# A change to a kernel

A Trainium2 kernel in raw Bass. Each change is traced through the code before it is run; then its result is given, and at the end why.

## The inputs

From the reference program:

~~~python
D_MODEL = 1024
BATCH = 1
SEQ = 512
DEPTH = 2
N_MIXERS = 2
N_MLA_LAYERS = (DEPTH + 1) // 2
N_DIFF_LAYERS = DEPTH // 2
MLA_NOPE = 128
MLA_ROPE = 64
MLA_V = 128
MLA_HEADS = D_MODEL // MLA_V
MLA_Q_LORA = 384
MLA_KV_LORA = 256
MLA_ROPE_THETA = 10000.0
DIFF_HEAD_DIM = 64
DIFF_HEADS = D_MODEL // (2 * DIFF_HEAD_DIM)
DIFF_ROT_DIM = DIFF_HEAD_DIM // 4
ROPE_THETA = 500000.0
D_FF = 4 * D_MODEL
Q_BLOCK = 128
DEEPNORM_ALPHA = (2 * DEPTH) ** 0.25
DEEPNORM_BETA = (8 * DEPTH) ** -0.25
LN_EPS = 1e-5
RMS_EPS = 1e-6
CHUNK = 64
FOX_HEADS = 8
FOX_HEAD_DIM = D_MODEL // FOX_HEADS
RET_HEADS = 4
RET_QK_DIM = D_MODEL // RET_HEADS
RET_V_DIM = 2 * D_MODEL // RET_HEADS
D_FF_2 = -(-8 * D_MODEL // (3 * 256)) * 256
ROPE_BASE = 10000.0
EPS = 1e-6
N_FOX_LAYERS = (DEPTH + 1) // 2
N_RET_LAYERS = DEPTH // 2
_drawn_inputs = setup_inputs
def setup_inputs(seed=0):
    out = dict(first_inputs(seed))
    for name, value in second_inputs(seed + 1).items():
        if name != "x":
            out[name + "_2"] = value
    return out
def setup_inputs(seed=0):
    import zlib
    import numpy as np
    out = dict(_drawn_inputs(seed))
    spreads = {}
    factors = {'mla_q_norm': 8.0,
     'mla_kv_norm': 8.0,
     'diff_lambda_q2': 8.0,
     'diff_subln': 5.651,
     'final_norm_2': 23.687,
     'norm_ffn_2': 2.692,
     'norm_mix_2': 2.89}
    for name, (base, spread) in spreads.items():
        noise = np.random.default_rng([zlib.crc32(name.encode()), seed]).standard_normal(out[name].shape)
        drawn = base * np.exp(spread * noise) if base else spread * noise
        out[name] = __import__('jax').numpy.asarray(drawn.astype(out[name].dtype))
    for name, factor in factors.items():
        out[name] = (out[name] * factor).astype(out[name].dtype)
    return out
~~~

## The kernel

This version passes the check below. Parts that the changes do not touch are left out, as marked.

~~~python
import math
from contextlib import ExitStack
import concourse.bass as bass
import numpy as np
from concourse import mybir
F32 = mybir.dt.float32
F32R = mybir.dt.float32r
I32 = mybir.dt.int32
ACT = mybir.ActivationFunctionType
ALU = mybir.AluOpType
AX = mybir.AxisListType.X
P = 128
T = 512
TT = T // P
D = 1024
KC = D // P
PAIRS = 4
NOPE, ROPE, MV = 128, 64, 128
# ... lines 19 to 23 left out
RH, RDK, RDV = 4, 256, 512
# ... lines 25 to 47 left out
def score_tiles(t):
    tiles = []
    for bank, places in DIFF_SCORES if t == "diff" else PLAIN_SCORES:
        end = len(tiles) + len(places)
        tiles += [(q, n, bank, at, end) for q, n, at in places]
    return tiles
def query_tiles(t):
    counts = {}
    for n, (q, *_) in enumerate(score_tiles(t)):
        counts[q] = n + 1
    return sorted(counts.items(), key=lambda x: x[1])
LAST_BANKS = (4, 5, 6, 7, 0, 1, 2, 3)
def output_banks(t, p):
    if p == PAIRS - 1:
        return LAST_BANKS
# ... lines 63 to 65 left out
TAIL = [(0, n) for n in range(4)] + [(1, n) for n in range(4)] + [(0, n) for n in range(4, 8)] + [(1, n) for n in range(4, 8)]
TAIL_BANK = {x: (4, 5, 6, 7, 0, 1, 2, 3, 0, 1, 2, 3, 0, 1, 2, 3)[n] for n, x in enumerate(TAIL)}
TAIL_COUNT = {x: n + 1 for n, x in enumerate(TAIL)}
def tiles_complete(groups):
    return [KC * (groups - 2) + TAIL_COUNT[1, 2 * tile + 1] for tile in range(TT)]
def rows_complete(groups):
# ... lines 72 to 77 stand in the diff
    return 3 if head == HEADS - 1 else 7
def query_bank(t, p, j):
    if t == "mla":
        return (5, 4)[j] if p == 0 else 5
    return (0, 1)[j] if p == 0 else (5, 6)[j]
# ... lines 83 to 86 left out
def value_bank(t, p, half):
    if t == "mla":
        return (2, 3)[half] if p == 0 else (6, 5)[half]
    return (7, 5)[half] if p == 0 else (5, 6)[half]
def rotated_bank(p):
    return 1 if p == 0 else 5
def along(i, counts):
    counts = list(counts)
# ... lines 95 to 97 left out
    step = counts[1] - counts[0]
    assert counts == [counts[0] + step * n for n in range(len(counts))] and counts[0] > 0
    return i * step + counts[0] if step else counts[0]
def plan():
    units, blocks = [], []
    def unit(name, dmas=1):
        units.append((name, dmas))
    def done(name, *parts):
        blocks.extend((name, x) for x in parts)
# ... lines 107 to 134 left out
    def swiglu(t):
        for g in range(G2 + 1):
            if g < G2:
                unit(f"{t}.g{g}"), done(f"{t}.g{g}", 0, 1)
                unit(f"{t}.u{g}"), done(f"{t}.u{g}", 0, 1)
            if g:
                unit(f"{t}.d{g - 1}")
            if 0 < g < G2 - 1:
                done(f"{t}.d{g - 1}", *range(KC))
# ... lines 144 to 149 left out
    for h in range(RH + 1):
        if h < RH:
            for x in "qk":
                unit(f"ret.{x}{h}"), done(f"ret.{x}{h}", 0, 1)
            for x in "vg":
                for part in range(2):
# ... lines 156 to 162 stand in the diff
NU = len(UNITS)
INDEX = {name: n for n, (name, _) in enumerate(UNITS)}
BLOCK = {b: n + 1 for n, b in enumerate(BLOCKS)}
UNIT_DONE = {}
for (_name, _), _n in BLOCK.items():
    UNIT_DONE[_name] = max(_n, UNIT_DONE.get(_name, 0))
LANDED, _sum = [], [0, 0]
for _n, (_name, _dmas) in enumerate(UNITS):
# ... lines 171 to 173 left out
ONCE_PER_HEAD = {"q_in": HEADS, "k_in": HEADS, "o_hi": HEADS, "o_lo": HEADS, "row_rec": TT * HEADS, "values": HEADS,
                 "turned": 3 * HEADS, "turned_in": 3 * HEADS, "probs": TT * HEADS, "v_in": TT * PAIRS, "acc": KC * PAIRS}
SHARED = [
    ("layernorm", ("ln0", "ln1", "ln2", "ln3"),
     {"mean": TT, "centered": TT, "sq": TT, "std": TT, "rstd": TT, "done": TT}),
    ("input", ("mla", "ffn0", "diff", "ffn1", "fox", "sw0", "ret", "sw1"), {"h_hi": KC, "h_lo": KC}),
    ("input", ("ffn0", "diff", "ffn1", "fox", "sw0", "ret", "sw1"), {"h_turned": KC}),
    ("rms", ("fox", "sw0", "ret", "sw1", "out"), {"sq": TT, "std": TT, "rstd": TT, "normed": TT}),
    ("relu_mlp", ("ffn0", "ffn1"), {"relu": 2 * G1, "squared": 2 * G1, "a_hi": 2 * G1, "a_lo": 2 * G1, "acc": KC * G1}),
    ("swiglu", ("sw0", "sw1"), {"silu": 2 * G2, "prod": 2 * G2, "a_hi": 2 * G2, "a_lo": 2 * G2, "acc": KC * G2}),
# ... lines 184 to 199 left out
def after(names, by=1):
    return [UNITS[INDEX[n] + by][0] for n in names]
# ... lines 202 to 204 left out
def memory(nc, ctx, dram):
    def sb(name, shape, dt=F32):
        return ctx.enter_context(nc.sbuf_tensor(name, shape, dt))
# ... lines 208 to 214 left out
    def upto(name, n):
        return sem(name), n + COUNTED.get(name, (name, 0))[1]
    m.sem, m.upto = sem, upto
    m.bank = [ctx.enter_context(nc.psum_tensor(f"bank{n}", [P, 512], F32)) for n in range(8)]
# ... lines 219 to 221 left out
    m.act_hi, m.act_lo = sb("act_hi", [P, 7, T], F32R), sb("act_lo", [P, 7, T], F32R)
    tok = sb("tokbuf", [P, KC * T])
    m.sq = tok[:, :].rearrange("p (k t) -> p k t", k=KC)
    m.normed = tok[:, 0:2 * D].rearrange("p (t d) -> p t d", t=2)
# ... lines 226 to 231 left out
    def view(at, n, a=None):
# ... lines 233 to 269 left out
    at = ROWS[name][0] + n
    return m.cols[:, at:at + 1]
def weight(m, names, width, kc):
    s = slot(names)
    return tuple(w[:, s, 0:width].rearrange("p (k n) -> p k n", k=kc) for w in (m.w_hi, m.w_lo))
def sp_program(m, sp):
    d, s = m.dram, m.sem
    def raw(names, at, width, kc=None):
# ... lines 278 to 286 left out
    def rows(w, first, n, c0=0, c1=D):
# ... lines 288 to 300 left out
    for name, (at, n) in ROWS.items():
# ... lines 302 to 398 left out
    def beside_sw1():
        sp.wait_ge(*m.upto("sw1_normed", TT))
# ... lines 401 to 405 left out
    def ret_head(hs, i=None):
        at = (lambda first, width: along(i, [first + width * h for h in hs]) if i is not None else first + width * hs[0])
# ... lines 408 to 414 left out
    def ret_out(hs, i=None):
        for half in range(2):
            names = [f"ret.o{half}{h}" for h in hs]
            first = i * 4 if i is not None else 4 * hs[0]
# ... lines 419 to 425 left out
    for name, part, first in (("v10", 1, 2 * D), ("g00", 0, 4 * D), ("g10", 1, 4 * D)):
# ... lines 427 to 455 left out
def pe_weights(m, pe, names, i=None):
    pe.wait_ge(*m.upto("w_lo_ready", along(i, [INDEX[n] + 1 for n in names])))
def pe_features(m, out, w, c0, x, kc):
    mm = m.nc.tensor.matmul
    for k in range(kc):
        hi, lo = w[0][:, k, c0:c0 + P], w[1][:, k, c0:c0 + P]
        mm(out, hi, x[0][:, k, :], start=k == 0, stop=False)
        mm(out, hi, x[1][:, k, :], start=False, stop=False)
        last = mm(out, lo, x[0][:, k, :], start=False, stop=k == kc - 1)
    last.then_inc(m.sem("blocks_done"), 1)
def pe_tokens(m, out, w, x, kc, t, n=256, c0=0):
    mm = m.nc.tensor.matmul
    for k in range(kc):
        hi, lo = x[0][:, k, t * P:(t + 1) * P], x[1][:, k, t * P:(t + 1) * P]
        mm(out, hi, w[0][:, k, c0:c0 + n], start=k == 0, stop=False)
        mm(out, hi, w[1][:, k, c0:c0 + n], start=False, stop=False)
        last = mm(out, lo, w[0][:, k, c0:c0 + n], start=False, stop=k == kc - 1)
    return last
def pe_first_blocks(m, pe, t, blocks):
    mm = m.nc.tensor.matmul
# ... lines 476 to 480 left out
    for k in range(KC):
        pe.wait_ge(*m.upto(f"{t}_h_lo", k + 1))
        for out, w, c0 in blocks:
            last = mm(out, w[0][:, k, c0:c0 + P], m.h_lo[:, k, :], start=False, stop=k == KC - 1)
            if k == KC - 1:
                last.then_inc(m.sem("blocks_done"), 1)
def pe_input_turn(m, pe, t, made, source, half):
    s, b, nc = m.sem, m.bank, m.nc
    pe.wait_ge(*m.upto(made, 2 * half + 2))
    if half:
        pe.wait_ge(*m.upto(f"{t}_h_lo", 4))
    for j in range(4):
        for k in (2 * j, 2 * j + 1):
            for tile in (2 * half, 2 * half + 1):
                at = 256 * (k % 2) + P * (tile % 2)
                last = nc.tensor.transpose(b[4 + j][:, at:at + P], source(tile)[:, k * P:(k + 1) * P], m.ident)
        last.then_inc(s(f"{t}_h_turned"), 1)
def pe_input(m, pe, t, made, source, added, count, unit, turned=False):
    s, b, nc = m.sem, m.bank, m.nc
    mm = nc.tensor.matmul
    for half in range(2):
        if half or not turned:
            pe_input_turn(m, pe, t, made, source, half)
        pe_weights(m, pe, [unit])
        pe.wait_ge(*m.upto(added, count - 2))
        w, cols = weight(m, [unit], 2048, KC), slice(256 * half, 256 * half + 256)
        for j in range(2):
            for k in range(KC):
                if j == 0 and k % 2 == 0:
                    pe.wait_ge(*m.upto(f"{t}_h_hi", 4 * half + k // 2 + 1))
                    pe.wait_ge(*m.upto(f"{t}_h_lo", 4 * half + k // 2 + 1))
                hi, lo = w[0][:, k, j * P:(j + 1) * P], w[1][:, k, j * P:(j + 1) * P]
                mm(b[j][:, cols], hi, m.h_hi[:, k, cols], start=k == 0, stop=False)
                mm(b[j][:, cols], hi, m.h_lo[:, k, cols], start=False, stop=False)
                last = mm(b[j][:, cols], lo, m.h_hi[:, k, cols], start=False, stop=k == KC - 1)
            if half:
                last.then_inc(s("blocks_done"), 1)
def pe_last_groups(m, pe, t, groups, beside):
    names = [f"{t}.d{groups - 2}", f"{t}.d{groups - 1}"]
    base = KC * (groups - 2)
    for which, n in TAIL:
        at = 2 * ((groups - 2 + which) % 2)
# ... lines 523 to 531 left out
        pe_tokens(m, m.bank[TAIL_BANK[which, n]][:, :], weight(m, [names[which]], 2048, 2),
                  (m.act_hi[:, at:at + 2, :], m.act_lo[:, at:at + 2, :]), 2, n // 2, 512, 512 * (n % 2)).then_inc(m.sem("blocks_done"), 1)
# ... lines 534 to 539 left out
        last = m.nc.tensor.matmul(out[:, t:t + 1], squares[:, t * P:(t + 1) * P], m.ones[:, 0:1], start=True, stop=True)
# ... lines 541 to 543 left out
        last = m.nc.tensor.matmul(out[:, t * P:(t + 1) * P], m.ones[:, :], m.diag[:, t, :], start=True, stop=True)
    return last
def pe_start(m, pe):
# ... lines 547 to 566 left out
    for n, (first, summed) in enumerate(((0, 1), (2, 3))):
        pe.wait_ge(*m.upto("lat_sq_summed", summed))
        pe_sums(m, m.sq[:, first, :], b[n][:, 0:TT]).then_inc(s("lat_sums"), 1)
# ... lines 570 to 576 left out
        for kb in kbs:
# ... lines 578 to 582 left out
def pe_values(m, pe, t, head, out):
    s, mm = m.sem, m.nc.tensor.matmul
# ... lines 585 to 593 left out
    for n, kb in enumerate((0, 1, 3, 2)):
        pe.wait_ge(*m.upto(f"{t}_turned_in", 3 * head + (1, 2, 2, 3)[n]))
        w = T - kb * P
        last = mm(out[:, kb * P:T], m.v[:, kb, j * P:(j + 1) * P], m.turned[:, TURNED[kb]:TURNED[kb] + w],
                  start=n == 0, stop=n == 3, skip_group_check=True)
    last.then_inc(s(f"{t}_values"), 1)
def pe_scores(m, pe, t, head):
    s, b, mm = m.sem, m.bank, m.nc.tensor.matmul
    p, j = head // 2, head % 2
    first = 2 if head == 0 and t != "mla" else head + 1
    pe.wait_ge(*m.upto(f"{t}_q_in", first))
    pe.wait_ge(*m.upto(f"{t}_k_in", first))
# ... lines 606 to 614 left out
    if t == "diff":
        places = {(q, n): (bank, at) for q, n, bank, at, _ in score_tiles("diff")}
        for q, n in DIFF_ISSUE:
            bank, at = places[q, n]
            w, half = (q + 1) * P, slice(64 * n, 64 * n + 64)
# ... lines 620 to 624 left out
    for q in range(TT):
# ... lines 626 to 629 left out
        if t == "mla":
            half = slice(ROPE * j, ROPE * j + ROPE)
# ... lines 632 to 635 left out
def pe_output(m, pe, t, p, ns, heads=(0, 1)):
    s, b, mm = m.sem, m.bank, m.nc.tensor.matmul
    w = weight(m, [f"{t}.o{p}"], 2048, 2)
    banks, at = output_banks(t, p), output_slot(p)
    for n in ns:
        out, cols = b[banks[n % len(banks)]][:, :], slice(512 * (n % 2), 512 * (n % 2) + 512)
        for j in heads:
            hi, lo = (a[:, at + j, n // 2 * P:n // 2 * P + P] for a in (m.act_hi, m.act_lo))
# ... lines 644 to 648 left out
        if 1 in heads:
            last.then_inc(s("blocks_done"), 1)
def pe_pairs(m, pe, t, before_q=None):
    s, b, mm = m.sem, m.bank, m.nc.tensor.matmul
# ... lines 653 to 659 left out
    def unit(x, p):
        return [f"mla.p{p}" if t == "mla" else f"{t}.{x}{p}"]
    def parts(x, p):
        sl = slot(unit(x, p))
        at, n, k = (0, 1152, 3) if x == "q" else (1152, 1024, 2)
# ... lines 665 to 697 left out
    def values(p, tile):
        out = b[value_bank(t, p, tile // 2)][:, 256 * (tile % 2):256 * (tile % 2) + 256]
        if t == "mla":
            if p and tile == 0:
                wait("k_in", 2 * p + 2)
            elif p and tile == 2:
                wait("pe_scaled", p + 1)
            w = tuple(a.rearrange("p k (j n) -> p k j n", j=2)[:, :, :, NOPE:NOPE + MV] for a in parts("k", p))
            for k in range(2):
                hi, lo = (a[:, k, tile * P:(tile + 1) * P] for a in kv_lat)
                mm(out, hi, w[0][:, k], start=k == 0, stop=False)
                mm(out, hi, w[1][:, k], start=False, stop=False)
                last = mm(out, lo, w[0][:, k], start=False, stop=k == 1)
            last.then_inc(s("blocks_done"), 1)
            return
        if tile == 0:
            pe_weights(m, pe, unit("v", p))
        if tile == 0 and p:
            wait("k_in", 2 * p + 1)
        elif tile == 2:
            wait("k_in", 2 * p + 2 if p else 1)
        pe_tokens(m, out, weight(m, unit("v", p), 2048, KC), h, KC, tile).then_inc(s("blocks_done"), 1)
    def head_values(head):
# ... lines 721 to 724 left out
        elif 0 < head < HEADS - 1:
            wait("o_lo", head)
# ... lines 727 to 735 left out
    def output(p, ns):
        if 0 in ns:
            pe_weights(m, pe, [f"{t}.o{p}"])
            wait("v_in", TT * min(p + 2, PAIRS))
            wait("o_lo", 2 * p + 2)
# ... lines 741 to 785 left out
    def attend_last():
# ... lines 787 to 797 left out
        wait("o_lo", 2 * p + 1), wait("acc", KC * p)
# ... lines 799 to 804 left out
        wait("o_lo", 2 * p + 2)
# ... lines 806 to 811 left out
def pe_fox_gates(m, pe):
    s, b, mm, nc = m.sem, m.bank, m.nc.tensor.matmul, m.nc
# ... lines 814 to 832 left out
def pe_relu_mlp(m, pe, t, beside):
# ... lines 834 to 841 left out
    def down(gs, i=None):
        names = [f"{t}.d{g}" for g in gs]
        at = 2 * (gs[0] % 2)
        pe_weights(m, pe, names, i)
        pe.wait_ge(*m.upto(f"{t}_a_lo", along(i, [2 * g + 2 for g in gs])))
        for n in range(KC):
            if n >= 4 or gs[0]:
                pe.wait_ge(*m.upto(f"{t}_acc", along(i, [KC * g + n - 3 for g in gs])))
            pe_tokens(m, b[4 + n % 4][:, :], weight(m, names, 2048, 2),
                      (m.act_hi[:, at:at + 2, :], m.act_lo[:, at:at + 2, :]), 2, n // 2, 512, 512 * (n % 2))\
                .then_inc(m.sem("blocks_done"), 1)
# ... lines 853 to 862 left out
def pe_swiglu(m, pe, t, beside):
# ... lines 864 to 872 left out
    def down(gs, i=None):
        names = [f"{t}.d{g}" for g in gs]
        at = 2 * (gs[0] % 2)
        pe_weights(m, pe, names, i)
        pe.wait_ge(*m.upto(f"{t}_a_lo", along(i, [2 * g + 2 for g in gs])))
        for n in range(KC):
            if n >= 4 or gs[0]:
                pe.wait_ge(*m.upto(f"{t}_acc", along(i, [KC * g + n - 3 for g in gs])))
            pe_tokens(m, b[4 + n % 4][:, :], weight(m, names, 2048, 2),
                      (m.act_hi[:, at:at + 2, :], m.act_lo[:, at:at + 2, :]), 2, n // 2, 512, 512 * (n % 2))\
                .then_inc(m.sem("blocks_done"), 1)
# ... lines 884 to 889 left out
    with pe.Fori(0, (G2 - 3) // 2) as i:
        for e in range(2):
            gs = range(2 + e, G2 - 1, 2)
            for x in "gu":
                for j in range(2):
                    wide(x, gs, i, j)
            down(range(1 + e, G2 - 2, 2), i)
    for x in "gu":
# ... lines 898 to 907 stand in the diff
        def left_before(sem, per, more):
            pe.wait_ge(*m.upto(f"ret_{sem}", along(i, [per * (x - 1) + more for x in hs])))
        def features(x, j):
            names = [f"ret.{x}{n}" for n in hs]
            if j == 0:
                pe_weights(m, pe, names, i)
            if x == "k" and not first:
                left("q_in", 2, j + 1)
            elif not first:
                left_before("g_in", TT, TT)
            bank = b[2 + j] if first and x == "k" else b[j]
            pe_features(m, bank[:, :], weight(m, names, 2048, KC), j * P, h, KC)
        def tokens(x, part):
            names = [f"ret.{x}{part}{n}" for n in hs]
            pe_weights(m, pe, names, i)
            w = weight(m, names, 2048, 4)
            for t in range(TT):
                if part == 0 and x == "g":
                    left("v_in", TT, t + 1)
                elif part == 0 and t < 2:
                    left("q_in" if first else "k_in", 2, t + 1)
                elif part == 0 and hs[0] > 1:
                    pe.wait_ge(*m.upto("ret_acc", along(i, [KC * (n - 2) + KC for n in hs])))
                for k in range(4):
                    hi, lo = (a[:, 4 * part + k, t * P:(t + 1) * P] for a in h)
                    out = b[(0, 1, 6, 7)[t]][:, :]
                    mm(out, hi, w[0][:, k, :], start=part == 0 and k == 0, stop=False)
                    mm(out, hi, w[1][:, k, :], start=False, stop=False)
                    last = mm(out, lo, w[0][:, k, :], start=False, stop=part == 1 and k == 3)
                last.then_inc(s("blocks_done"), 1)
        def scores():
# ... lines 939 to 945 stand in the diff
                              start=j == 0, stop=j == 1)
                last.then_inc(s("ret_scores"), 1)
        def values():
# ... lines 949 to 955 stand in the diff
                    last = mm(b[2 + q][:, :], m.ra[:, at:at + P], m.rv[:, kb, :], start=kb == 0, stop=kb == q)
                last.then_inc(s("ret_values"), 1)
        def turn():
            left_before("gated", TT, TT)
            for c in range(4):
                for q in range(TT):
                    last = nc.tensor.transpose(b[2 + c][:, q * P:(q + 1) * P], m.ry[:, q, c * P:(c + 1) * P], m.ident)
                last.then_inc(s("ret_turned"), 1)
        def output():
            left_before("o_lo", 4, 4)
            for half in range(2):
# ... lines 967 to 998 stand in the diff
    def turn(t, made, source):
        return lambda: pe_input_turn(m, pe, t, made, source, 0)
    pe_start(m, pe)
    pe_pairs(m, pe, "mla")
    pe_input(m, pe, "ffn0", "ln0_done", residual, "mla_acc", KC * PAIRS, "ffn0.u0")
    pe_relu_mlp(m, pe, "ffn0", turn("diff", "ln1_done", residual))
    pe_pairs(m, pe, "diff", lambda: pe_input(m, pe, "diff", "ln1_done", residual, "ffn0_acc", KC * G1, "diff.q0", True))
    pe_input(m, pe, "ffn1", "ln2_done", residual, "diff_acc", KC * PAIRS, "ffn1.u0")
    pe_relu_mlp(m, pe, "ffn1", turn("fox", "fox_normed", normed))
    pe_pairs(m, pe, "fox", lambda: pe_input(m, pe, "fox", "fox_normed", normed, "ffn1_acc", KC * G1, "fox.q0", True))
# ... lines 1009 to 1016 stand in the diff
    width = SLOT if names[0].startswith("mla.p") else 2048
    act.wait_ge(*m.upto(f"w_landed{sl}", along(i, [LANDED[INDEX[n]] for n in names])))
    if n0 >= 2:
        act.wait_ge(*m.upto("blocks_done", along(i, [UNIT_DONE[UNITS[INDEX[n] - 2][0]] for n in names])))
    m.nc.scalar.activation(m.w_hi[:, sl, 0:width], m.w_raw[:, sl, 0:width], ACT.Copy).then_inc(m.sem("w_hi_ready"), 1)
def act_rope(m, act, t, steps):
    s, run = m.sem, m.nc.scalar.activation
# ... lines 1024 to 1030 left out
def act_start(m, act):
    s, b, run = m.sem, m.bank, m.nc.scalar.activation
    act_split(m, act, ["kv"])
    for k in range(KC):
        act.wait_ge(*m.upto("x_turned", k + 1))
        run(m.h_hi[:, k, :], b[k][:, :], ACT.Copy).then_inc(s("mla_h_hi"), 1)
    act_split(m, act, ["pe"])
    act.wait_ge(*m.upto("cols_turned", 1))
    run(m.cols[:, :], b[7][:, 0:NROWS], ACT.Copy).then_inc(s("cols_in"), 1)
    act_rope(m, act, "mla", ROPE_STEPS)
    act_split(m, act, ["cq"])
    def latent(n, bank, name, part, gain, at):
        act.wait_ge(*m.upto("blocks_done", BLOCK[name, part]))
        if n == 0:
            act.wait_ge(*m.upto("cols_in", 1))
        run(m.act_hi[:, n, :], bank[:, :], ACT.Copy, scale=col(m, gain, at)).then_inc(s("lat_hi"), 1)
# ... lines 1047 to 1057 left out
    for n, (bank, rows) in enumerate(((b[0], m.rb[:, :]), (b[1], m.rb_q))):
        act.wait_ge(*m.upto("lat_spread", n + 1))
        run(rows, bank[:, :], ACT.Copy).then_inc(s("lat_rows"), 1)
def act_high(m, act, t, half):
    for j in range(4):
        act.wait_ge(*m.upto(f"{t}_h_turned", 4 * half + j + 1))
        m.nc.scalar.activation(m.h_hi[:, 2 * j:2 * j + 2, 256 * half:256 * half + 256],
                               m.bank[4 + j][:, :].rearrange("p (k t) -> p k t", k=2), ACT.Copy).then_inc(m.sem(f"{t}_h_hi"), 1)
def act_std(m, act, t, tile, eps, bias=0.0):
    s, run = m.sem, m.nc.scalar.activation
# ... lines 1068 to 1087 left out
def act_rms(m, act, t, added, complete, first, second):
    def scale(tile):
        act.wait_ge(*m.upto(added, complete[tile]))
        act_std(m, act, t, tile, 1)
    scale(0), scale(1)
    if first:
        act_split(m, act, [first])
    scale(2)
    act_high(m, act, t, 0)
    scale(3)
    act_split(m, act, [second])
    act_high(m, act, t, 1)
def act_pairs(m, act, t):
    s, b, run = m.sem, m.bank, m.nc.scalar.activation
# ... lines 1102 to 1108 left out
    def turned(head):
        for n, w in enumerate((512, 512, 256)):
            act.wait_ge(*m.upto(f"{t}_turned", 3 * head + n + 1))
            run(m.turned[:, 512 * n:512 * n + w], b[n][:, 0:w], ACT.Copy).then_inc(s(f"{t}_turned_in"), 1)
    def head_out(head):
# ... lines 1114 to 1125 left out
        else:
            run(m.act_hi[:, output_slot(head // 2) + head % 2, :], out[:, :], ACT.Copy).then_inc(s(f"{t}_o_hi"), 1)
# ... lines 1128 to 1132 left out
    def values(p, half):
        names = [f"mla.p{p}" if t == "mla" else f"{t}.v{p}"]
        for tile in (2 * half, 2 * half + 1):
            part = tile | 1
            act.wait_ge(*m.upto("blocks_done", BLOCK[names[0], f"v{part}" if t == "mla" else part]))
            src = b[value_bank(t, p, half)][:, 256 * (tile % 2):256 * (tile % 2) + 256]
            scale = m.rcol[:, tile:tile + 1] if t == "mla" else 1.0
            run(m.v[:, tile, :], src, ACT.Copy, scale=scale).then_inc(s(f"{t}_v_in"), 1)
    def split(name):
        act_split(m, act, [name])
# ... lines 1143 to 1198 left out
    s, b, run = m.sem, m.bank, m.nc.scalar.activation
# ... lines 1200 to 1204 left out
    run(e, e, ACT.Exp, scale=-1.0).then_inc(s("fox_gate_steps"), 1)
# ... lines 1206 to 1208 left out
def act_fox_sums(m, act):
    s, run = m.sem, m.nc.scalar.activation
    act.wait_ge(*m.upto("fox_c_turned", 1))
    act.wait_ge(*m.upto("fox_c_clear", 1))
    run(m.c_rows[0:8, :], m.bank[0][0:8, :], ACT.Copy, scale=-1.0).then_inc(s("fox_c_high"), 1)
    act.wait_ge(*m.upto("sel_in", 16))
    run(m.sel_r[0:64, :, :], m.sel[0:64, :, :], ACT.Copy).then_inc(s("fox_sel"), 1)
def act_relu_mlp(m, act, t):
    s, b, run = m.sem, m.bank, m.nc.scalar.activation
    def up(gs, i=None):
# ... lines 1219 to 1221 left out
        for j in range(2):
            act.wait_ge(*m.upto("blocks_done", block_done(i, names, j)))
# ... lines 1224 to 1227 left out
            run(m.act_hi[:, 2 * (gs[0] % 2) + j, :], m.relu[:, j, :], ACT.Square).then_inc(s(f"{t}_a_hi"), 1)
# ... lines 1229 to 1242 left out
def act_swiglu(m, act, t):
    s, b, run = m.sem, m.bank, m.nc.scalar.activation
    def gate(gs, i=None):
        if gs[0]:
            act_split(m, act, after([f"{t}.g{g}" for g in gs]), i)
        for j in range(2):
            act.wait_ge(*m.upto("blocks_done", block_done(i, [f"{t}.g{g}" for g in gs], j)))
# ... lines 1250 to 1252 left out
    def up(gs, i=None):
        act_split(m, act, after([f"{t}.u{g}" for g in gs]), i)
        for j in range(2):
            act.wait_ge(*m.upto(f"{t}_prod", along(i, [2 * g + j + 1 for g in gs])))
            run(m.act_hi[:, 2 * (gs[0] % 2) + j, :], m.prod[:, j, :], ACT.Copy).then_inc(s(f"{t}_a_hi"), 1)
    def down(gs, i=None):
        act_split(m, act, after([f"{t}.d{g}" for g in gs]), i)
    gate([0]), up([0])
    gate([1]), up([1]), down([0])
    with act.Fori(0, (G2 - 3) // 2) as i:
        for e in range(2):
            gs = range(2 + e, G2 - 1, 2)
            gate(gs, i), up(gs, i), down(range(1 + e, G2 - 2, 2), i)
# ... lines 1266 to 1272 stand in the diff
            act_split(m, act, names, i)
        if project:
            if hs[0]:
                split([f"ret.k{n}" for n in hs])
            split([f"ret.v0{n}" for n in hs])
        if attend:
            left_before("y_mean", TT, TT)
            run(m.y_std[:, :], m.y_mean[:, :, 1], ACT.Sqrt, bias=m.eps[:, 1:2]).then_inc(s("ret_y_std"), 1)
            left_before("y_shift", 1, 1)
# ... lines 1282 to 1293 stand in the diff
                    names = [f"ret.{x}{part}{n}" for n in hs]
                    if (x, part) != ("v", 0):
                        split(after(names))
                if x == "g" and attend:
                    left_before("gated", TT, TT)
                for t in range(TT):
# ... lines 1300 to 1312 stand in the diff
        act.wait_ge(*m.upto("sw1_acc", tiles_complete(G2)[tile]))
        act_std(m, act, "out", tile, 1)
def act_program(m, act):
    s = m.sem
    act_start(m, act)
# ... lines 1318 to 1321 left out
    run = m.nc.scalar.activation
# ... lines 1323 to 1327 left out
    act.wait_ge(*m.upto("wf_in", 32))
    run(m.wf_hi[:, :, :], m.wf[:, :, :], ACT.Copy).then_inc(s("fox_wf_hi"), 1)
    act_layernorm(m, act, "ln3", "fox", "fox.q0", "fox.k0")
    act_pairs(m, act, "fox")
    act_rms(m, act, "sw0", "fox_acc", rows_complete(PAIRS), None, "sw0.u0")
# ... lines 1333 to 1339 stand in the diff
def dve_rope(m, dve, t, n_in):
    s, v = m.sem, m.nc.vector
    c = 2 * (t == "diff")
    step = [0]
    def done(ins):
        ins.then_inc(s(f"{t}_rope_steps"), 1)
        step[0] += 1
        if step[0] < ROPE_STEPS:
            dve.wait_ge(*m.upto(f"{t}_rope_steps", step[0]))
    dve.wait_ge(*m.upto("pos_in", 16 * n_in))
    dve.wait_ge(*m.upto("consts_in", 16))
    done(v.tensor_copy(m.ang, m.pos.bitcast(I32)))
    done(v.tensor_scalar(m.ang, m.ang, m.rope_cols[:, c:c + 1], None, ALU.mult))
    done(v.tensor_scalar(m.turns, m.ang, 1 / (2 * math.pi), ROUND, ALU.mult, ALU.add))
    done(v.tensor_scalar(m.turns, m.turns, -ROUND, None, ALU.add))
    for part in TWO_PI:
        done(v.scalar_tensor_tensor(out=m.ang, in0=m.turns, scalar=-part, in1=m.ang, op0=ALU.mult, op1=ALU.add))
    done(v.tensor_scalar(m.ang, m.ang, -3.1415925, 3.1415925, ALU.max, ALU.min))
# ... lines 1358 to 1372 left out
def dve_start(m, dve):
# ... lines 1374 to 1377 left out
    for k in range(KC):
        dve.wait_ge(*m.upto("mla_h_hi", k + 1))
        v.tensor_tensor(m.h_lo[:, k, :], b[k][:, :], m.h_hi[:, k, :].bitcast(F32), ALU.subtract).then_inc(s("mla_h_lo"), 1)
    dve_rope(m, dve, "mla", 1)
    def latent(n, bank, gain, at):
        dve.wait_ge(*m.upto("lat_sq", n + 1))
        v.scalar_tensor_tensor(out=m.act_lo[:, n, :], in0=bank[:, :], scalar=col(m, gain, at), in1=m.act_hi[:, n, :].bitcast(F32),
                               op0=ALU.mult, op1=ALU.subtract).then_inc(s("lat_lo"), 1)
# ... lines 1386 to 1392 left out
    dve.wait_ge(*m.upto("blocks_done", BLOCK["pe", 0]))
# ... lines 1394 to 1401 left out
        at = TT * n
# ... lines 1403 to 1409 left out
def residual_block(m, t, n):
    tile, half = (n % TT, n // TT) if t == "ret" else (n // 2, n % 2)
    return m.x[:, tile, 512 * half:512 * half + 512]
def dve_add_block(m, dve, t, n, bank, names, part, i, steps, first, sums=False, before=None):
    s, v = m.sem, m.nc.vector
    x = residual_block(m, t, n)
    dve.wait_ge(*m.upto("blocks_done", block_done(i, names, part)))
    if not first:
        dve.wait_ge(*m.upto(f"{t}_acc", before or along(i, [KC * (g - 1) + n + 1 for g in steps])))
    if sums:
        v.scalar_tensor_tensor(out=x, in0=x, scalar=1.0, in1=bank[:, :], op0=ALU.mult, op1=ALU.add,
                               accum_out=m.x_sum[:, n:n + 1]).then_inc(s(f"{t}_acc"), 1)
    elif first and t in POST_NORMED:
        v.scalar_tensor_tensor(out=x, in0=x, scalar=ALPHA, in1=bank[:, :], op0=ALU.mult, op1=ALU.add).then_inc(s(f"{t}_acc"), 1)
    else:
        v.tensor_tensor(x, x, bank[:, :], ALU.add).then_inc(s(f"{t}_acc"), 1)
def dve_low(m, dve, t, half):
    for j in range(4):
        dve.wait_ge(*m.upto(f"{t}_h_hi", 4 * half + j + 1))
        hi, lo = (h[:, 2 * j:2 * j + 2, 256 * half:256 * half + 256] for h in (m.h_hi, m.h_lo))
# ... lines 1430 to 1447 left out
        at = slice(2 * tile, 2 * tile + 1), slice(2 * tile + 1, 2 * tile + 2)
# ... lines 1449 to 1477 left out
def dve_pairs(m, dve, t, end):
# ... lines 1479 to 1481 left out
        for nth, (q, n, bank, at, _) in enumerate(score_tiles(t)):
# ... lines 1483 to 1491 left out
    def normalize(head, nths=range(TT)):
        for nth in nths:
# ... lines 1494 to 1498 left out
            if t == "diff":
# ... lines 1500 to 1505 left out
                if nth == TT - 1:
                    first = m.row_sum[:, :].rearrange("p (q n) -> p q n", n=2)[:, :, 0]
# ... lines 1508 to 1511 left out
    def take(x, p, j):
        name = f"mla.p{p}" if t == "mla" else f"{t}.{x}{p}"
        dve.wait_ge(*m.upto("blocks_done", BLOCK[name, f"{x}{j}" if t == "mla" else j]))
        bank = b[(query_bank if x == "q" else key_bank)(t, p, j)]
# ... lines 1516 to 1543 left out
    def take_rotated(p):
        dve.wait_ge(*m.upto("blocks_done", BLOCK[f"mla.p{p}", "pe"]))
# ... lines 1546 to 1559 left out
    def head_low(head):
        dve.wait_ge(*m.upto(f"{t}_o_hi", head + 1))
        at, out = output_slot(head // 2) + head % 2, b[values_bank(head)]
        if t == "diff":
            v.scalar_tensor_tensor(out=m.act_lo[:, at, :], in0=out[:, :], scalar=m.lam[:, 6:7], in1=m.act_hi[:, at, :].bitcast(F32),
                                   op0=ALU.mult, op1=ALU.subtract).then_inc(s("diff_o_lo"), 1)
        else:
            v.tensor_tensor(m.act_lo[:, at, :], out[:, :], m.act_hi[:, at, :].bitcast(F32), ALU.subtract).then_inc(s(f"{t}_o_lo"), 1)
# ... lines 1568 to 1618 left out
def dve_fox_gates(m, dve, take):
# ... lines 1620 to 1629 left out
    v.scalar_tensor_tensor(out=e, in0=u, scalar=-1.0, in1=e, op0=ALU.add, op1=ALU.subtract).then_inc(s("fox_log1p"), 1)
# ... lines 1631 to 1634 left out
    v.scalar_tensor_tensor(out=log_f, in0=z, scalar=0.0, in1=ln, op0=ALU.min, op1=ALU.subtract).then_inc(s("fox_log1p"), 1)
# ... lines 1636 to 1642 left out
    v.scalar_tensor_tensor(out=m.c_rows[32:40, :], in0=b[0][0:8, :], scalar=-1.0, in1=m.c_rows[0:8, :].bitcast(F32),
                           op0=ALU.mult, op1=ALU.subtract).then_inc(s("fox_c_low"), 1)
def dve_lambda(m, dve):
# ... lines 1646 to 1654 left out
    v.tensor_tensor(m.lam[:, 4:5], m.lam[:, 2:3], m.lam[:, 3:4], ALU.subtract).then_inc(s("lam_steps"), 1)
# ... lines 1656 to 1661 left out
        def add(n):
            before = base + TAIL_COUNT[0, n] if which else base - KC + n + 1
            dve_add_block(m, dve, t, n, m.bank[TAIL_BANK[which, n]], [f"{t}.d{groups - 2 + which}"], n, None, None, False, sums and which == 1, before)
        return add
    return adder(0), adder(1)
def dve_relu_mlp(m, dve, t, norm, end):
    s, b, v = m.sem, m.bank, m.nc.vector
    def up(gs, i=None):
        for j in range(2):
# ... lines 1671 to 1675 left out
            v.tensor_tensor(m.act_lo[:, at, :], m.square[:, j, :], m.act_hi[:, at, :].bitcast(F32), ALU.subtract).then_inc(s(f"{t}_a_lo"), 1)
# ... lines 1677 to 1698 left out
def dve_swiglu(m, dve, t, end):
    s, b, v = m.sem, m.bank, m.nc.vector
    def up(gs, i=None):
        at = 2 * (gs[0] % 2)
        for j in range(2):
            dve.wait_ge(*m.upto("blocks_done", block_done(i, [f"{t}.u{g}" for g in gs], j)))
# ... lines 1705 to 1710 left out
            v.tensor_tensor(m.act_lo[:, at + j, :], m.prod[:, j, :], m.act_hi[:, at + j, :].bitcast(F32), ALU.subtract)\
                .then_inc(s(f"{t}_a_lo"), 1)
    def down(gs, i=None):
        for n in range(KC):
            dve_add_block(m, dve, t, n, b[4 + n % 4], [f"{t}.d{g}" for g in gs], n, i, gs, gs[0] == 0)
    def last_groups():
# ... lines 1717 to 1719 left out
        end(adds[1], lambda n: adds[0](4 + n))
    up([0]), up([1]), down([0])
    with dve.Fori(0, (G2 - 3) // 2) as i:
        for e in range(2):
            gs = range(2 + e, G2 - 1, 2)
            up(gs, i), down(range(1 + e, G2 - 2, 2), i)
    up([G2 - 1])
# ... lines 1727 to 1733 stand in the diff
            out, scale = (m.q, 1.0) if x == "q" else (m.k, RET_SCALE)
            t = [m.rtmp[:, n, :] for n in range(4)]
            steps = s(f"ret_{x}_steps")
            def before(n):
                dve.wait_ge(steps, along(i, [3 * h + n for h in hs]))
            if x == "k":
                dve.wait_ge(*m.upto("ret_q_roped", along(i, [h + 1 for h in hs])))
            elif hs[0]:
                dve.wait_ge(*m.upto("ret_k_roped", along(i, hs)))
            for j in range(2):
                dve.wait_ge(*m.upto("blocks_done", block_done(i, [f"ret.{x}{h}" for h in hs], j)))
                bank = b[2 + j] if hs[0] == 0 and x == "k" else b[j]
# ... lines 1746 to 1748 left out
            dve.wait_ge(*m.upto(f"ret_{x}_in", along(i, [2 * h + 2 for h in hs])))
            before(2)
            v.tensor_tensor(out[:, 0, :], t[0], t[3], ALU.subtract).then_inc(steps, 1)
            v.tensor_tensor(out[:, 1, :], t[2], t[1], ALU.add).then_inc(s(f"ret_{x}_roped"), 1)
            before(3)
        if attend:
            head = along(i, [h - 1 for h in hs]) if hs[0] > 1 else hs[0] - 1
            for n, kb in enumerate((0, 1, 3, 2)):
                bank, at = TURN_AT[kb]
                w = T - kb * P
# ... lines 1759 to 1768 stand in the diff
                v.bn_stats(m.y_stats[:, q, :], b[2 + q][:, :]).then_inc(s("ret_y_stats"), 1)
            left_before("y_stats", TT, TT)
            v.memset(m.y_shift[:, :], 0.0).then_inc(s("ret_y_cleared"), 1)
            for q in range(TT):
                v.bn_aggr(m.y_mean[:, q, :], m.y_stats[:, q, :]).then_inc(s("ret_y_mean"), 1)
            left_before("y_std", 1, 1)
            v.reciprocal(m.y_rstd[:, :], m.y_std[:, :]).then_inc(s("ret_y_rstd"), 1)
# ... lines 1776 to 1805 stand in the diff
        dve_rms_tile(m, dve, "out", tile, m.x[:, tile, :], 5)
    add(0), add(1), scale(0), held(0), held(1), scale(1), held(2), held(3), add(2), scale(2), add(3), scale(3)
def dve_program(m, dve):
    dve_start(m, dve)
    def layernorm(n, t, to):
        return lambda add, complete, held: dve_layernorm(m, dve, add, f"{t}_acc", complete, f"ln{n}", n + 1, to, held)
# ... lines 1812 to 1823 left out
    m.nc.vector.tensor_tensor(m.wf_lo[:, :, :], m.wf[:, :, :], m.wf_hi[:, :, :].bitcast(F32), ALU.subtract).then_inc(m.sem("fox_wf_lo"), 1)
    dve_pairs(m, dve, "fox", lambda add, _, held: dve_rms(m, dve, whole_tile(add), "sw0", 2, held))
    dve_swiglu(m, dve, "sw0", lambda add, held: dve_rms(m, dve, whole_tile(add), "ret", 3, held))
    dve_retention(m, dve, lambda add: dve_rms(m, dve, add, "sw1", 4, lambda n: None))
    dve_swiglu(m, dve, "sw1", lambda add, held: dve_end(m, dve, whole_tile(add), held))
def two_blocks(nc, dram):
    with ExitStack() as ctx:
        m = memory(nc, ctx, dram)
        block = ctx.enter_context(nc.Block())
# ... lines 1833 to 1848 left out
    at = np.arange(P)
# ... lines 1850 to 1886 left out
~~~

## The check

Each version is built for the chip and then run in the instruction-level simulator with its race detector on. The run must end, and the outputs must be finite and agree with the reference within bounds. A version can fail by a data race, a semaphore race, a deadlock, NaN or inf, wrong values, a read of memory that it has not written, or a refusal by the build. The simulator fills memory that was never written with NaN and refuses most reads of bytes that still belong to an earlier tile. The race detector takes semaphore waits and drains, with what follows from them, as order. Queue order serves between TensorE's matmuls and transposes, except in the row-tile case below; on another engine it does not order a compute instruction's write after an earlier compute instruction's read, whatever the distance. It also counts as data races, when nothing orders them, two engines on one PSUM bank and 32-partition quadrant, reads included; two matmuls from different row tiles of one tiling mode into one bank and quadrant; and two Pool instructions in which different Q7 cores both read or both write the same 16 partitions, the cores being counted from each operand's start partition. A wait on an engine's compute instruction covers its earlier compute instructions. Most reads of SBUF or PSUM bytes last written under another tensor's name are refused, padding included.

## Change 1, to the kernel above

~~~diff
--- before.py
+++ after.py
@@ -72,6 +72,10 @@
     return [KC * (groups - 1) + 2 * tile + 2 for tile in range(TT)]
 def halves_complete(groups):
     return [KC * (groups - 1) + TT + tile + 1 for tile in range(TT)]
+RET_TAIL = [(0, 0), (0, 1), (0, 2), (1, 0), (1, 1), (0, 3), (1, 2), (1, 3)]
+RET_COMPLETE = [RET_TAIL.index((1, tile)) + 1 for tile in range(TT)]
+RET_BANKS = (0, 1, 6, 7)
+RET_SLOTS = (4, 5, 6, 0)
 def output_slot(p):
     return 0 if p == PAIRS - 1 else 5
 def values_bank(head):
@@ -156,7 +160,11 @@
                     unit(f"ret.{x}{part}{h}"), done(f"ret.{x}{part}{h}", *range(TT))
         if h:
             for half in range(2):
-                unit(f"ret.o{half}{h - 1}"), done(f"ret.o{half}{h - 1}", *range(4))
+                unit(f"ret.o{half}{h - 1}")
+                if h < RH:
+                    done(f"ret.o{half}{h - 1}", *range(4))
+    for half, tile in RET_TAIL:
+        done(f"ret.o{half}{RH - 1}", tile)
     swiglu("sw1")
     return units, blocks
 UNITS, BLOCKS = plan()
@@ -898,10 +906,10 @@
         for j in range(2):
             wide(x, [G2 - 1], None, j)
     pe_last_groups(m, pe, t, G2, beside)
-def pe_retention(m, pe):
+def pe_retention(m, pe, beside):
     s, b, mm, nc = m.sem, m.bank, m.nc.tensor.matmul, m.nc
     h = (m.h_hi, m.h_lo)
-    def step(i, hs, project, attend):
+    def step(i, hs, project, attend, write=True):
         first = hs[0] == 0
         def left(sem, per, more):
             pe.wait_ge(*m.upto(f"ret_{sem}", along(i, [per * x + more for x in hs])))
@@ -939,7 +947,7 @@
             left_before("k_roped", 1, 1)
             for kb in (0, 1, 3, 2):
                 bank, at = TURN_AT[kb]
-                if kb == 2 and hs[0] > 1:
+                if kb == 2 and project and hs[0] > 1:
                     pe.wait_ge(*m.upto("ret_acc", along(i, [KC * (n - 2) + 5 for n in hs])))
                 for j in range(2):
                     last = mm(b[2 + bank][:, at:at + T - kb * P], m.k[:, j, kb * P:(kb + 1) * P], m.q[:, j, kb * P:T],
@@ -949,7 +957,7 @@
             left_before("decayed", TT, TT)
             left_before("v_in", TT, TT)
             for q in range(TT):
-                if q == 3 and hs[0] > 1:
+                if q == 3 and project and hs[0] > 1:
                     pe.wait_ge(*m.upto("ret_acc", along(i, [KC * (n - 2) + 6 for n in hs])))
                 for kb in range(q + 1):
                     at = TURNED[kb] + (q - kb) * P
@@ -967,32 +975,69 @@
                 names = [f"ret.o{half}{n - 1}" for n in hs]
                 pe_weights(m, pe, names, i)
                 for n in range(4):
-                    if half and project:
+                    if half:
                         left_before("acc", KC, n + 1)
-                    elif n >= 2 and project:
+                    elif n >= 2:
                         left("g_in", TT, n + 1)
-                    bank = b[4 + n] if project else b[LAST_BANKS[4 * half + n]]
-                    pe_tokens(m, bank[:, :], weight(m, names, 2048, 4), (m.act_hi[:, 0:4, :], m.act_lo[:, 0:4, :]), 4, n, 512)\
+                    pe_tokens(m, b[4 + n][:, :], weight(m, names, 2048, 4), (m.act_hi[:, 0:4, :], m.act_lo[:, 0:4, :]), 4, n, 512)\
                         .then_inc(s("blocks_done"), 1)
+        def held(half, tiles):
+            h = RH - 2
+            name = f"ret.o{half}{h}"
+            if 0 in tiles:
+                pe_weights(m, pe, [name])
+            for n in tiles:
+                if half:
+                    pe.wait_ge(*m.upto("ret_acc", KC * h + n + 1))
+                else:
+                    pe.wait_ge(*m.upto("ret_g_in", TT * (RH - 1) + n + 1))
+                pe_tokens(m, b[RET_BANKS[n]][:, :], weight(m, [name], 2048, 4), (m.act_hi[:, 0:4, :], m.act_lo[:, 0:4, :]), 4, n, 512)\
+                    .then_inc(s("blocks_done"), 1)
+        def last_output():
+            h = RH - 1
+            for n, (half, tile) in enumerate(RET_TAIL):
+                name = f"ret.o{half}{h}"
+                if tile == 0:
+                    pe_weights(m, pe, [name])
+                if n == 2:
+                    pe.wait_ge(*m.upto("ret_acc", KC * h))
+                w, out = weight(m, [name], 2048, 4), b[LAST_BANKS[n]][:, :]
+                for k in range(4):
+                    if n == 0:
+                        pe.wait_ge(*m.upto("ret_o_lo", 4 * h + (k + 1 if k else 2)))
+                    hi, lo = (a[:, RET_SLOTS[k], tile * P:(tile + 1) * P] for a in (m.act_hi, m.act_lo))
+                    mm(out, hi, w[0][:, k, :], start=k == 0, stop=False)
+                    mm(out, hi, w[1][:, k, :], start=False, stop=False)
+                    last = mm(out, lo, w[0][:, k, :], start=False, stop=k == 3)
+                last.then_inc(s("blocks_done"), 1)
+                if n == len(RET_TAIL) - 2:
+                    beside()
+        if not project:
+            scores()
+            held(0, (0, 1))
+            values()
+            held(0, (2, 3)), held(1, (0, 1))
+            turn()
+            held(1, (2, 3))
+            last_output()
+            return
         if attend:
             scores()
-        if project and not first:
+        if not first:
             features("q", 0), features("q", 1)
         if attend:
             values()
-        if project:
-            features("k", 0), features("k", 1)
+        features("k", 0), features("k", 1)
         if attend:
             turn()
-        if project:
-            for x in "vg":
-                tokens(x, 0), tokens(x, 1)
-        if attend:
+        for x in "vg":
+            tokens(x, 0), tokens(x, 1)
+        if attend and write:
             output()
     step(None, [0], True, False)
     step(None, [1], True, True)
-    with pe.Fori(0, RH - 2) as i:
-        step(i, list(range(2, RH)), True, True)
+    step(None, [2], True, True)
+    step(None, [3], True, True, False)
     step(None, [RH], False, True)
 def pe_program(m, pe):
     residual, normed = residual_tile(m), normed_tile(m)
@@ -1009,8 +1054,8 @@
     pe_input(m, pe, "sw0", "sw0_normed", normed, "fox_acc", KC * PAIRS, "sw0.g0")
     pe_swiglu(m, pe, "sw0", turn("ret", "ret_normed", normed))
     pe_input(m, pe, "ret", "ret_normed", normed, "sw0_acc", KC * G2, "ret.q0", True)
-    pe_retention(m, pe)
-    pe_input(m, pe, "sw1", "sw1_normed", normed, "ret_acc", KC * RH, "sw1.g0")
+    pe_retention(m, pe, lambda: pe_input_turn(m, pe, "sw1", "sw1_normed", normed, 0))
+    pe_input(m, pe, "sw1", "sw1_normed", normed, "ret_acc", KC * RH, "sw1.g0", True)
     pe_swiglu(m, pe, "sw1", lambda: None)
 def act_split(m, act, names, i=None):
     n0, sl = INDEX[names[0]], slot(names)
@@ -1266,7 +1311,7 @@
     gate([G2 - 1]), up([G2 - 1]), down([G2 - 2])
 def act_retention(m, act):
     s, b, run = m.sem, m.bank, m.nc.scalar.activation
-    def step(i, hs, project, attend):
+    def step(i, hs, project, attend, write=True):
         def left_before(sem, per, more):
             act.wait_ge(*m.upto(f"ret_{sem}", along(i, [per * (x - 1) + more for x in hs])))
         def split(names):
@@ -1282,12 +1327,13 @@
             for q in range(TT):
                 run(m.ry[:, q, :], b[2 + q][:, :], ACT.Identity, scale=m.y_rstd[:, q:q + 1], bias=m.y_shift[:, q:q + 1])\
                     .then_inc(s("ret_y_normed"), 1)
-        if project:
-            split([f"ret.v1{n}" for n in hs])
+        split([f"ret.v1{n}" for n in hs] if project else [f"ret.o0{RH - 1}"])
         if attend:
             for c in range(4):
                 left_before("turned", 4, c + 1)
-                run(m.act_hi[:, c, :], b[2 + c][:, :], ACT.Copy).then_inc(s("ret_o_hi"), 1)
+                if c == 3 and not project:
+                    act.wait_ge(*m.upto("blocks_done", UNIT_DONE[f"ret.o1{RH - 2}"]))
+                run(m.act_hi[:, c if project else RET_SLOTS[c], :], b[2 + c][:, :], ACT.Copy).then_inc(s("ret_o_hi"), 1)
         if project:
             for x in "vg":
                 for part in range(2):
@@ -1300,13 +1346,16 @@
                     act.wait_ge(*m.upto("blocks_done", block_done(i, names, t)))
                     run((m.rv if x == "v" else m.rg)[:, t, :], b[(0, 1, 6, 7)[t]][:, :], ACT.Copy if x == "v" else ACT.Silu)\
                         .then_inc(s(f"ret_{x}_in"), 1)
-        if attend:
-            for half in range(2):
-                split(after([f"ret.o{half}{n - 1}" for n in hs]))
+        if attend and project:
+            split(after([f"ret.o0{n - 1}" for n in hs]))
+            if write:
+                split(after([f"ret.o1{n - 1}" for n in hs]))
+        if not project:
+            split([f"ret.o1{RH - 1}"])
     step(None, [0], True, False)
     step(None, [1], True, True)
-    with act.Fori(0, RH - 2) as i:
-        step(i, list(range(2, RH)), True, True)
+    step(None, [2], True, True)
+    step(None, [3], True, True, False)
     step(None, [RH], False, True)
 def act_end(m, act):
     for tile in range(TT):
@@ -1333,7 +1382,7 @@
     act_swiglu(m, act, "sw0")
     act_rms(m, act, "ret", "sw0_acc", tiles_complete(G2), "ret.q0", "ret.k0")
     act_retention(m, act)
-    act_rms(m, act, "sw1", "ret_acc", halves_complete(RH), None, "sw1.u0")
+    act_rms(m, act, "sw1", "ret_acc", [KC * (RH - 1) + n for n in RET_COMPLETE], "sw1.g0", "sw1.u0")
     act_swiglu(m, act, "sw1")
     act_end(m, act)
 ROPE_STEPS = 8
@@ -1727,7 +1776,7 @@
     last_groups()
 def dve_retention(m, dve, end):
     s, b, v = m.sem, m.bank, m.nc.vector
-    def step(i, hs, project, attend):
+    def step(i, hs, project, attend, write=True):
         def left_before(sem, per, more):
             dve.wait_ge(*m.upto(f"ret_{sem}", along(i, [per * (x - 1) + more for x in hs])))
         def take(x):
@@ -1759,10 +1808,18 @@
                 left_before("scores", TT, (1, 3, 3, 4)[n])
                 decay = m.decay[:, bass.ds(head, 1), 0:w] if i is not None else m.decay[:, head, 0:w]
                 v.tensor_tensor(m.ra[:, TURNED[kb]:TURNED[kb] + w], b[2 + bank][:, at:at + w], decay, ALU.mult).then_inc(s("ret_decayed"), 1)
+        def held(n):
+            h = RH - 2
+            dve_add_block(m, dve, "ret", n, b[RET_BANKS[n % 4]], [f"ret.o{n // 4}{h}"], n % 4, None, [h], False)
+        def low(c, at):
+            left_before("o_hi", 4, c + 1)
+            v.tensor_tensor(m.act_lo[:, at, :], b[2 + c][:, :], m.act_hi[:, at, :].bitcast(F32), ALU.subtract).then_inc(s("ret_o_lo"), 1)
         if project:
             if hs[0] == 0:
                 dve.wait_ge(*m.upto("ret_tables_in", 32))
             take("q")
+        else:
+            held(0), held(1)
         if attend:
             for q in range(TT):
                 left_before("values", TT, q + 1)
@@ -1776,30 +1833,41 @@
             left_before("y_rstd", 1, 1)
             v.scalar_tensor_tensor(out=m.y_shift[:, :], in0=m.y_mean[:, :, 0], scalar=-1.0, in1=m.y_rstd[:, :], op0=ALU.mult, op1=ALU.mult)\
                 .then_inc(s("ret_y_shift"), 1)
+            if not project:
+                held(2), held(3)
             left_before("g_in", TT, TT)
             for q in range(TT):
                 left_before("y_normed", TT, q + 1)
                 v.tensor_tensor(m.ry[:, q, :], m.ry[:, q, :], m.rg[:, q, :], ALU.mult).then_inc(s("ret_gated"), 1)
         if project:
             take("k")
-        if attend:
-            for c in range(4):
-                left_before("o_hi", 4, c + 1)
-                v.tensor_tensor(m.act_lo[:, c, :], b[2 + c][:, :], m.act_hi[:, c, :].bitcast(F32), ALU.subtract).then_inc(s("ret_o_lo"), 1)
-            def add(n):
-                bank = b[4 + n % 4] if project else b[LAST_BANKS[n]]
-                dve_add_block(m, dve, "ret", n, bank, [f"ret.o{n // 4}{h - 1}" for h in hs], n % 4, i, [h - 1 for h in hs], hs[0] == 1)
-            if project:
+            if attend:
+                for c in range(4):
+                    low(c, c)
+            if attend and write:
                 for n in range(KC):
-                    add(n)
-            else:
-                for n in range(TT):
-                    add(n)
-                end(lambda tile: add(TT + tile))
+                    dve_add_block(m, dve, "ret", n, b[4 + n % 4], [f"ret.o{n // 4}{h - 1}" for h in hs], n % 4, i, [h - 1 for h in hs], hs[0] == 1)
+            return
+        held(4), held(5)
+        for c in range(3):
+            low(c, RET_SLOTS[c])
+        held(6)
+        low(3, RET_SLOTS[3])
+        held(7)
+        def add(n):
+            half, tile = RET_TAIL[n]
+            block = TT * half + tile
+            dve_add_block(m, dve, "ret", block, b[LAST_BANKS[n]], [f"ret.o{half}{RH - 1}"], tile, None, None, False, False, KC * (RH - 2) + block + 1)
+        done = [0]
+        def add_upto(tile):
+            for n in range(done[0], RET_COMPLETE[tile]):
+                add(n)
+            done[0] = RET_COMPLETE[tile]
+        end(add_upto)
     step(None, [0], True, False)
     step(None, [1], True, True)
-    with dve.Fori(0, RH - 2) as i:
-        step(i, list(range(2, RH)), True, True)
+    step(None, [2], True, True)
+    step(None, [3], True, True, False)
     step(None, [RH], False, True)
 def dve_end(m, dve, add, held):
     def scale(tile):
~~~

### Trace

1. Hunks in order:
   - `RET_TAIL`, `RET_COMPLETE` = [4, 5, 7, 8], `RET_BANKS` and `RET_SLOTS` are new constants.
   - `plan()` orders head 3's output blocks by `RET_TAIL`; the unit order stays.
   - `pe_retention` gains `beside` and `write`. The waits on `ret_acc` in scores and values now need `project`, and `output()` loses its last-step form.
   - New `held` uses banks 0, 1, 6, 7 and `act_*[0:4]`. New `last_output` uses `LAST_BANKS` and slots 4, 5, 6, 0. The Fori becomes steps 2 and 3, and step 3 has `write=False`.
   - `pe_program` passes the sw1 turn as `beside` and calls `pe_input` with `turned=True`.
   - - ACT moves the splits of `ret.o03` and `sw1.g0`, and redirects the `act_hi` slots.
   - - DVE gains `held`, `low` and `add_upto`, and its `add` is rewritten.

2. Block numbering. At h=3, `o02` and `o12` get their blocks after `g13`. At h=4 only the units `o03` and `o13` are added, and the eight tail blocks follow. PE issues held(0: 0,1), held(0: 2,3), held(1: 0,1), held(1: 2,3), then the `RET_TAIL` order. The increments of `blocks_done` therefore match `BLOCKS`. The turn inside `beside` increments only `sw1_h_turned`, so the count is not disturbed.

3. Weight splits on ACT. In step 3 the loop over `"vg"` splits g03, g13 and o02, then `split(after(o02))` gives o12, and `write=False` stops there. Step 4 splits o03, which waits for `UNIT_DONE["ret.o02"]`, met by held(0: 2,3). Then comes o13, behind o12. `act_rms` next splits `sw1.g0`, which waits for o03's last block, tail position 6. Each unit is split once and in index order.

4. Does the tail turn deadlock? `beside()` runs after n=6 and waits `sw1_normed` >= 2. Tile 1 needs `RET_COMPLETE[1]` = 5 blocks, and tile 2 needs 7. All of these are issued before the turn; only tile 3 needs block 8. The body of `dve_rms` is left out, so its exact order of `add(3)` and `scale(1)` is not visible. The turn writes banks 4 to 7, whose tail readers are adds 0 to 3, and those precede normed tile 1.

5. Banks in held. `b[RET_BANKS[n]]` with half 0 waits `ret_g_in` >= 12+n+1, so the Silu read of that same bank is complete. Half 1 waits `ret_acc` >= 16+n+1, the add of block n of half 0. The banks close on those two lines.

6. Operands in held. It reads `m.act_hi[:, 0:4, :]` and `m.act_lo[:, 0:4, :]`, which hold head 2's output. Their writers run in step 3: ACT `run(m.act_hi[:, c ...` incrementing `ret_o_hi` to 12, and DVE `low(c, c)` incrementing `ret_o_lo` to 12. The old reader was `output()`, which begins `left_before("o_lo", 4, 4)`; for hs=[3] that is 4*2+4 = 12. With `if attend and write: output()` and write False, that wait is gone from step 3. Does `held` bring it back? Its waits are `pe_weights` (`w_lo_ready`), `ret_g_in` and `ret_acc`. None names `ret_o_lo`.

7. Does anything else PE waited for cover `ret_o_lo` = 12? The DVE order in step 3 is: decays, `take("q")`, stats, gating, `take("k")`, then `low(0..3)`, with no adds.
   - `k_roped` = 4 comes from `take("k")`, before the lows.
   - `tokens("v", 0)` waits `k_in` 7 and 8, also before them, and for t=2,3 `ret_acc` >= 8+8 = 16, which is head 1's adds in step 2.
   - `tokens("g", 0)` waits `ret_v_in` 13 to 16 on ACT. This covers ACT's `o_hi` copies, which precede it. ACT itself waits for `y_mean`, `y_shift`, `gated`, `turned`, `blocks_done` and landings, none from a DVE low.
   - `ret_g_in` is ACT again.
   
   The hi half is ordered; the lo half is not. The printed DVE retention code does no weight splitting, so `w_lo_ready` is not incremented there. Its producer is in left-out lines, but the low half of o02 depends on its weight, not on `ret_o_lo`, as far as printed lines show.

8. The same missing wait is met even earlier. Step 4 opens with `scores()`, whose only wait before its first matmul is `left_before("k_roped", 1, 1)`, value 3+1 = 4. The scores write `b[2 + bank]`. Step 3's `low(c, c)` reads `b[2 + c]` for c = 0..3, banks 2 to 5, after `k_roped` reached 4. In steps 2 and 3 the `o_lo` wait inside the preceding step's `output()` kept PE behind those reads. Between steps 3 and 4 nothing does. PE's write of scores into bank 2 and DVE's subtraction from bank 2 are on two engines, same bank, all quadrants, with no semaphore path between them.

9. The `project` guards removed from step 4: bank 4's old add readers are head 1's, finished by `ret_acc` >= 13 in step 3's scores; bank 5's by 14 in its values. Those removals are sound by themselves; the open access is the low read of step 3. For `values()` in step 4, `left_before("decayed", TT, TT)` = 16 lies after step 3's lows in DVE order, so it closes from there on. Scores and held(0: 0,1) both stand before it.

10. `last_output` for n=0 waits `ret_o_lo` >= 14, 14, 15, 16, so its own operands are covered. Slot 0 rewriting: ACT waits `UNIT_DONE["ret.o12"]` for c=3, and DVE's low(3) follows `o_hi` 16, so held's reads of slot 0 are over.

11. Weighing. The tail, the splits, the block order and the held banks hold together. Dropping `output()` from step 3 also drops PE's only wait on `ret_o_lo` 12. Step 4's scores then overwrite banks 2 to 4 without order against DVE's reads, and held reads `act_lo[0:4]` without order against DVE's writes. Timing may well leave the values right, but the detector goes by waits. The forecast is a data race, first on the PSUM banks of the scores. The residual doubt is a left-out program whose `w_lo_ready` might carry the order; even then `scores()` precedes `pe_weights` for o02.

Verdict before the run: it fails with a data race (chance of passing: 7 in 100).

### Result

The version failed with a data race.

~~~text
PsumBankConflict: PSUM bank conflict (core 0): PE WRITE(bank2) and the earlier DVE READ(bank2) both use PSUM bank 2, partitions 0-31, and nothing orders them: the earlier instruction is DVE instruction #1608 and engine PE is only synchronized with DVE instructions through #1607.
Prior Instruction I-14770 : DVE TensorTensor wait:S[ret_o_hi]>=9 out=[dt.float32r@act_lo_set:[[3584, 128], [1, 512]]] in=[dt.float32@bank2_set:[[512, 128], [1, 512]], dt.float32@act_hi_set:[[3584, 128], [1, 512]]] op=AluOpType.subtract  update:S[ret_o_lo]++1
Current Instruction I-10693 :  PE Matmult wait:S[ret_k_roped]>=4 out=[dt.float32@bank2_set:[[512, 128], [1, 512]]] in=[dt.float32@work_set:[[11520, 128], [1, 512]], dt.float32@work_set+1024:[[11520, 128], [1, 128]]] start_tensor_calc=True stop_tensor_calc=False tile_size=(128, 128) tile_position=(0, 0) 
~~~

## Trying a fix

Step 8 found it: the matmul after `ret_k_roped` >= 4 meets step 3's `low(0, 0)` read of bank 2, after `ret_o_hi` >= 9. PE needs `ret_o_lo` 12. `last_output` repeats the slip: bank 4 opens at 14, but `low(2)` reads it until 15.

~~~diff
--- before.py
+++ after.py
@@ -1005,5 +1005,5 @@
                 for k in range(4):
                     if n == 0:
-                        pe.wait_ge(*m.upto("ret_o_lo", 4 * h + (k + 1 if k else 2)))
+                        pe.wait_ge(*m.upto("ret_o_lo", 4 * h + max(k + 1, 3)))
                     hi, lo = (a[:, RET_SLOTS[k], tile * P:(tile + 1) * P] for a in (m.act_hi, m.act_lo))
                     mm(out, hi, w[0][:, k, :], start=k == 0, stop=False)
@@ -1014,4 +1014,5 @@
                     beside()
         if not project:
+            left_before("o_lo", 4, 0)
             scores()
             held(0, (0, 1))
~~~

The first wait asks for 4*3+0 = 12, so all four lows of step 3 precede the scores and `held`. Their turns are already issued, so it cannot deadlock there. The second asks for 15, 15, 15, 16; `low(2)` needs only `held` blocks issued before `last_output`. The remaining risk is in the left-out `dve_rms` and SP loads around the earlier sw1 turn, which is likely of the same form as sw0's. Chance of passing: 85 in 100.

The patched version passed the check.

The run confirms the two waits together; neither was tested alone, and the patched version was not run on a chip. They cure both faults. Given up is the overlap of step 3's lows with step 4's scores, and `last_output`'s start at 14. The forecast's "`low(2)` needs only `held` blocks" is false: it also needs ACT's copy, `ret_o_hi` 15, behind `turn()`. Its remark on `dve_rms` and the SP loads guessed at left-out lines.

## Why change 1 failed

The deciding rule is the check's, and the Trainium skill's page on PSUM gives it too: two engines on one bank and quadrant must be ordered, reads included. A collision on a chip corrupts reads.

Before the change, `left_before("o_lo", 4, 4)` at the head of `output()` in the step for head 3 kept PE behind those reads. PE's long v and g projections stand in between, so whether a chip would actually collide is not run.

The trace in hindsight. The forecast was right, and by the reported cause. Step 8 decided it, and step 6 found the removed wait of 12.

Step 11 is false where it says "The tail, the splits, the block order and the held banks hold together". The tail's n=0 matmul writes bank 4 after `ret_o_lo` 14, while `low(2)`, the last reader of bank 4 after ACT's copy, brings 15. Step 10 tested only the operands of that matmul, not its output bank. The patched version waits for 15 there, but no run showed this fault by itself.

The result settles the doubt about `w_lo_ready` for the scores. The banks of the scores rest on `TURN_AT`, left out; the message confirms bank 2. Step 4 leaned on the unseen `dve_rms`; the patched version ran to its end with the early turn in place.

To carry over. When a change skips or postpones a block on one engine, list the waits that block held and recompute whether the next write to each PSUM bank still follows that bank's last reader, and whether each operand read later is still ordered after its writer. Check a matmul's output bank as well as its operands.
